# A change to a kernel

A Trainium2 kernel in raw Bass. Each change is traced through the code before it is run; then its result is given, and at the end why.

## The inputs

From the reference program:

~~~python
D_MODEL = 1024
BATCH = 1
SEQ = 512
DEPTH = 1
DEC_BATCH = 1
DEC_SEQ = 64
PAST_LEN = 512
CHUNK = 64
Q_BLOCK = 128
EPS = 1e-6
SSM_HEADS = 16
SSM_HEAD_DIM = 64
SSM_INNER = SSM_HEADS * SSM_HEAD_DIM
SSM_GROUPS = 2
SSM_STATE = 128
CONV_W = 4
CONV_DIM = SSM_INNER + 2 * SSM_GROUPS * SSM_STATE
SB_HEADS = 8
SB_HEAD_DIM = 64
SB_INNER = SB_HEADS * SB_HEAD_DIM
MEM_LEN = 256
MEM_HEADS = 4
MEM_HEAD_DIM = D_MODEL // MEM_HEADS
MOE_GROUPS = 4
EXPERTS_PER_GROUP = 4
N_EXPERTS = MOE_GROUPS * EXPERTS_PER_GROUP
TOP_K_INNER = 2
D_FF_EXPERT = 512
IN_SIZES = (SSM_INNER, CONV_DIM, SSM_HEADS, SB_INNER, SB_INNER, SB_INNER, D_MODEL, D_MODEL)
IN_COLS = sum(IN_SIZES)
kernel_name = "hybrid_ssd_stickbreak_hmoe_stream_step"
~~~

The reference program's inputs, by name, type and shape:

~~~text
x_prompt: float32 [1, 512, 1024]
x_sample: float32 [1, 64, 1024]
cache_sb_k: float32 [1, 1, 512, 8, 64]
cache_sb_v: float32 [1, 1, 512, 8, 64]
state_ssm: float32 [1, 1, 16, 64, 128]
state_conv: float32 [1, 1, 3, 1536]
cache_mem_k: float32 [1, 1, 256, 4, 256]
cache_mem_v: float32 [1, 1, 256, 4, 256]
mem_prompt: float32 [1, 256, 1024]
norm_mix: float32 [1, 1024]
w_in: float32 [1, 1024, 6160]
conv_w: float32 [1, 4, 1536]
conv_b: float32 [1, 1536]
dt_bias: float32 [1, 16]
a_log: float32 [1, 16]
d_skip: float32 [1, 16]
ssm_norm: float32 [1, 1024]
w_ssm_br: float32 [1, 1024, 1024]
w_sb_br: float32 [1, 512, 1024]
w_out: float32 [1, 1024, 1024]
norm_mem_q: float32 [1, 1024]
norm_mem_kv: float32 [1, 1024]
w_mem_q: float32 [1, 1024, 1024]
w_mem_kv: float32 [1, 1024, 2048]
w_mem_o: float32 [1, 1024, 1024]
norm_ffn: float32 [1, 1024]
w_group_router: float32 [1, 1024, 4]
w_expert_router: float32 [1, 1024, 16]
w_gate_e: float32 [1, 16, 1024, 512]
w_up_e: float32 [1, 16, 1024, 512]
w_down_e: float32 [1, 16, 512, 1024]
norm_final: float32 [1024]
~~~

## The kernel

This version passes the check below. Parts that the changes do not touch are left out, as marked.

~~~python
from contextlib import ExitStack
import numpy as np
import concourse.bass as bass
from concourse import mybir
F32 = mybir.dt.float32
F32R = mybir.dt.float32r
U32 = mybir.dt.uint32
BF16 = mybir.dt.bfloat16
ACT = mybir.ActivationFunctionType
ALU = mybir.AluOpType
AX = mybir.AxisListType
P = 128
D = 1024
KD = D // P
LP, LS = 512, 64
T = LP + LS
CH = [(0, 128), (128, 128), (256, 128), (384, 128), (512, 64)]
NC_ = len(CH)
# ... lines 19 to 22 left out
NE, FF, TOPG, EPG = 16, 512, 4, 4
# ... lines 24 to 28 left out
BIG = 1.0e30
C_Z, C_X, C_DT, C_Q, C_K, C_V, C_GS, C_GB = 0, 1024, 2560, 2576, 3088, 3600, 4112, 5136
NRAW, NHI = 4, 2
WT = 2048
NMRAW, NMHI = 8, 6
NXG = 4
class Arena:
    def __init__(self, nc, words):
        self.nc, self.words, self.at, self.count = nc, words, 0, 0
        self.base = -(-nc.sbuf_base // 32) * 32
# ... lines 39 to 41 left out
    def back(self, at):
        self.at = at
    def flat(self, n, dtype=F32):
        n += -n % 8
        self.count += 1
        t = self.nc.alloc_sbuf_tensor_at(f"buf{self.count}", [P, n * (1 if dtype is F32 else 2)], dtype,
                                         offset=self.base + 4 * self.at)
        self.offset[t.name] = (self.base + 4 * self.at, n)
        self.at += n
        assert self.at <= self.words, (self.at, self.words)
        return t
    def view(self, *shape):
        return shaped(self.flat(int(np.prod(shape))), shape)
# ... lines 55 to 73 left out
def bc(ap, shape):
    return ap.to_broadcast(list(shape))
def encoder_step(nc, I, O):
    ctx = ExitStack()
    with ctx:
        sem_names = []
        def sem(name):
            assert name not in sem_names
# ... lines 82 to 84 left out
        A = Arena(nc, WORDS)
        r32 = A.rounded
        ps = ctx.enter_context(nc.psum_tensor("ps", [P, 8 * 512], F32))
        bank = lambda b, n=1: ps[:, b * 512:(b + n) * 512]
        def pair(b, np_=P):
# ... lines 90 to 96 stand in the diff
        HTH, HTH_F, HTH_END = A.guarded(KD, T)
        A.back(NC_ * D)
        HT, HT_F, HT_END = A.guarded(KD, T)
        IDENT = A.view(P)
        tsuf = A.mark()
        TSUF = A.view(P)
# ... lines 103 to 109 left out
        RI = A.view(24)
# ... lines 111 to 121 left out
        MSLOT = [A.view(WT) for _ in range(6)]
        A.back(ring)
        OSLOT = [A.view(2 * WT) for _ in range(3)]
        base = A.mark()
# ... lines 126 to 137 left out
        KR = A.view(NC_, 512)
# ... lines 139 to 146 left out
        PKR = A.view(4, 512)
# ... lines 148 to 192 left out
        at = A.mark()
# ... lines 194 to 219 left out
        late = A.mark()
# ... lines 221 to 225 left out
        OT_2 = A.view(KD, P)
# ... lines 227 to 230 left out
        XNR = A.view(NC_, D)
# ... lines 232 to 237 left out
        XG = [A.view(D) for _ in range(NXG)]
# ... lines 239 to 242 left out
        A.back(spot + NXG * D)
        GT = [A.view(KD, P) for _ in range(2)]
        GF = GT[0].rearrange("p k n -> p (k n)")
        GTH = [A.view(KD, P) for _ in range(2)]
# ... lines 247 to 257 stand in the diff
        A.back(late)
# ... lines 259 to 271 stand in the diff
        R12 = A.view(2, NC_)
        R12O = A.view(2, NC_)
        GATE = A.view(NE)
# ... lines 275 to 277 left out
        PC = A.view(NC_)
        TWO = A.half(NC_, 5)
# ... lines 280 to 285 stand in the diff
        vec_loaded = sem("vec_loaded")
        past_loaded = sem("past_loaded")
        ring_loaded = [sem(f"ring_loaded{i}") for i in range(NRAW)]
        wh_ready, wl_ready = sem("wh_ready"), sem("wl_ready")
        ah_ready, al_ready = sem("ah_ready"), sem("al_ready")
# ... lines 291 to 299 left out
        ss_ready, rl_ready, ri_ready, xn_ready, tp_psum, ht_ready = (
            sem(n) for n in ("ss_ready", "rl_ready", "ri_ready", "xn_ready", "tp_psum", "ht_ready"))
        N_A, N_G, N_I, N_F = 0, 7, 12, 17
# ... lines 303 to 311 left out
        tiles = []
        def add_tiles(w, c0, n, width=256):
# ... lines 314 to 330 left out
        W_MO = add_tiles(I["w_mem_o"][0], 0, D)
        landed, tot = [], [0] * NRAW
        for n, (parts, _) in enumerate(tiles):
# ... lines 334 to 368 left out
        A_HT, A_YSB, A_ZS, A_MG, A_MT, A_HT2, A_OT = 0, 5, 6, 14, 22, 23, 28
# ... lines 370 to 398 left out
        mo_psum, x2_ready = sem("mo_psum"), sem("x2_ready")
        half_added, two_ready = sem("half_added"), sem("two_ready")
# ... lines 401 to 412 left out
        wr_loaded, hn_stored = sem("wr_loaded"), sem("hn_stored")
        lg_psum, route, route_exp, pos_psum, g_ready, g_psum = (
            sem(n) for n in ("lg_psum", "route", "route_exp", "pos_psum", "g_ready", "g_psum"))
        route_const, idx_ready, gains_loaded = sem("route_const"), sem("idx_ready"), sem("gains_loaded")
        mring_loaded = [sem(f"mring_loaded{i}") for i in range(NMRAW)]
        xg_loaded = [sem(f"xg_loaded{i}") for i in range(NXG)]
        y_stored = [sem(f"y_stored{i}") for i in range(2)]
        (gt_psum, gt_ready, ew_used, sg_ready, he_ready, het_psum, het_ready, yo_ready) = (
            sem(n) for n in ("gt_psum", "gt_ready", "ew_used", "sg_ready", "he_ready", "het_psum", "het_ready",
                             "yo_ready"))
        fin_loaded = [sem(f"fin_loaded{i}") for i in range(2)]
# ... lines 424 to 430 stand in the diff
        U_ = 10
# ... lines 432 to 434 left out
        MO_IN = 10
# ... lines 436 to 457 left out
        def norm_banks(i, b0):
            return bank(b0 + 2 * (i % 2), 2).rearrange("p (c n) -> p c n", c=KD)
        def norm_turn(pe, i, src, n, b0):
            pe.wait_ge(xn_ready, i + 1)
            if i >= 2:
                pe.wait_ge(ht_ready, i - 1)
            for c in range(KD):
                last = nc.tensor.transpose(norm_banks(i, b0)[:, c, 0:n], src[:, c * P:(c + 1) * P], IDENT[:n, :n])
            last.then_inc(tp_psum, 1)
        def norm_gain(dve, i, gain, n, b0, dst):
            dve.wait_ge(tp_psum, i + 1)
            nc.vector.tensor_tensor(dst, norm_banks(i, b0)[:, :, 0:n], bc(gain.unsqueeze(2), [P, KD, n]),
                                    ALU.mult).then_inc(ht_ready, 1)
# ... lines 471 to 477 stand in the diff
        def go(dve, ins):
            route_count[0] += 1
            rstep(dve, route_count[0], ins)
        def router_prepare(dve):
# ... lines 482 to 484 left out
            go(dve, nc.vector.tensor_copy(IDENT_B, IDENT))
            dve.wait_ge(wr_loaded, 96)
            go(dve, nc.vector.tensor_tensor(WR, WR, bc(G_FFN.unsqueeze(2), [P, KD, 20]), ALU.mult))
# ... lines 488 to 494 stand in the diff
        def one_hot(dve, e, buf):
            nc.vector.tensor_tensor(buf, bc(IOTA.unsqueeze(1), [P, NC_, P]),
                                    bc(POSB[:, :, e:e + 1], [P, NC_, P]), ALU.is_equal).then_inc(g_ready, 1)
        def row_index(dve, e0, e1):
            slots = bank(7)[:, 5 * e0:5 * e1].rearrange("p (e n) -> p e n", n=5)
# ... lines 500 to 556 stand in the diff
            go(dve, v.tensor_scalar(DEN, EX, 1.0, None, ALU.add))
            go(dve, v.reciprocal(GA, DEN))
            go(dve, v.tensor_tensor(GA, GA, PSEL, ALU.mult))
            go(dve, v.tensor_tensor(GB_, GA, EX, ALU.mult))
# ... lines 561 to 582 left out
        def rows_step(dve, part):
# ... lines 584 to 597 left out
            else:
                token_rows(dve, S2, R2F, 1)
                v.tensor_copy(FLAG[:, 1:2].bitcast(U32), FLAG[:, 0:1]).then_inc(idx_ready, 1)
        def token_rows(dve, s_, r, i):
            v = nc.vector
            go(dve, v.tensor_tensor(TMP, POSP, s_, ALU.mult))
# ... lines 604 to 639 stand in the diff
        GROUPS = tuple((e, min(e + 2, NE)) for e in range(3, NE, 2))
        ROWS_AT = 3 + 2 * len(GROUPS) + 1
        def route_group(pe, g):
            for e in range(*GROUPS[g]):
                pe.wait_ge(g_ready, e + 1)
                last = slot_rows(pe, e, GM[e % 3], 0, 5)
            last.then_inc(g_psum, 1)
        def turn_one_hots(pe, step):
            if step == 0:
# ... lines 649 to 655 stand in the diff
                                            start=True, stop=True)
            else:
                for i in range(2):
                    last = nc.tensor.matmul(bank(7)[:, i * LS:(i + 1) * LS], GM[(NS_ + i) % 3][0:LS, 4, :], IDENT_B[0:LS, 0:LS],
# ... lines 660 to 666 stand in the diff
                nc.scalar.copy(r32(GMT[step][:, 0:LP]), bank(7)).then_inc(ht_ready, 1)
            else:
                nc.scalar.copy(r32(GMT[0][:, LP:T]), bank(7)[:, 0:LS]).then_inc(dp_psum, 1)
                nc.scalar.copy(r32(GMT[1][:, LP:T]), bank(7)[:, LS:2 * LS]).then_inc(ht_ready, 1)
        SC_BANK = (0, 2, 6, 4, 0)
        HALF = D // 2
        def spread(m, i, halves_=(0, 1), ready=None):
            t0, n = CH[m]
            for h in halves_:
                if ready:
                    nc.tensor.wait_ge(yol_ready, 2 + h)
                for y in (YOH[i], YOL[i]):
                    last = nc.tensor.matmul(bank(SC_BANK[m] + h)[:n, :], r32(GMT[i][:, t0:t0 + n]), r32(y[:, HALF * h:HALF * (h + 1)]),
                                            start=(i == 0 and y is YOH[i]), stop=(i == 1 and y is YOL[i]))
# ... lines 681 to 687 stand in the diff
            spread(0, 1, ready=True).then_inc(sc_psum, 1)
# ... lines 689 to 694 left out
        E_TILES = []
# ... lines 696 to 702 left out
        expert_tiles("w_gate_e", 0)
        for e in range(NE):
            expert_tiles("w_up_e", e)
            if e + 1 < NE:
                expert_tiles("w_gate_e", e + 1)
            expert_tiles("w_down_e", e)
        NT = len(E_TILES)
        def used(name, e):
# ... lines 711 to 720 stand in the diff
            if t >= NT:
                return
            if t >= NMHI:
                act.wait_ge(ew_used, t - NMHI + 1)
            act.wait_ge(mring_loaded[t % NMRAW], 16 * (t // NMRAW + 1))
            nc.scalar.copy(e_hi(t), e_raw(t)).then_inc(wh_ready, 1)
# ... lines 727 to 733 stand in the diff
            return A_E + (1 if e == 0 else 2 * e)
        def a_hidden(e):
            return A_E + (2 * e + 3 if e + 1 < NE else 2 * e + 2)
        def experts_sp(sp):
            sp.wait_ge(mo_psum, MO_IN + 1)
            sp.wait_ge(late_stored, 16 * 4)
# ... lines 740 to 753 stand in the diff
                sp.dma_start(e_raw(t), E_TILES[t]).then_inc(mring_loaded[t % NMRAW], 16)
                if t == 20:
                    sp.dma_start(NF, I["norm_final"].rearrange("(a d) -> a d", a=1).to_broadcast([P, D])).then_inc(gains_loaded, 16)
        def turn_tokens(src):
            rows = src.rearrange("t (p k) -> t k p", k=KD)
            for c in range(KD):
                last = nc.tensor.transpose(bank(0, 2)[:, c * P:(c + 1) * P], rows[:, c, :], IDENT)
            return last
# ... lines 762 to 765 left out
        def turn_hidden(he):
            rows = he.rearrange("t (p k) -> t k p", k=4)
# ... lines 768 to 770 left out
        def expert_down(het, w):
            for h in range(2):
                for c in range(4):
                    last = nc.tensor.matmul(bank(5 + h), het[:, c, :], w[:, c, 512 * h:512 * (h + 1)],
# ... lines 775 to 781 stand in the diff
                    last = nc.tensor.matmul(bank(b), r32(a[:, k, :]), w[:, i, :], start=(k == 0 and j == 0),
# ... lines 783 to 789 stand in the diff
                    for j, (a, w) in enumerate(((heth, e_hi(t)), (heth, e_lo(t)), (hetl, e_hi(t)))):
# ... lines 791 to 815 stand in the diff
                    rows("w_gate_e", e + 1, 2, 0)
# ... lines 817 to 821 left out
                if e:
                    pe.wait_ge(al_ready, a_hidden(e - 1))
# ... lines 824 to 841 left out
        def experts_act(act):
            def silu(e):
                act.wait_ge(ew_used, used("w_gate_e", e))
                if e:
                    act.wait_ge(he_ready, e)
                nc.scalar.activation(SG, bank(2), ACT.Silu).then_inc(sg_ready, 1)
            def tokens_high(e):
                act.wait_ge(gt_psum, e + 1)
# ... lines 850 to 860 stand in the diff
                t = 6 + 6 * e
                for i in range(2):
                    expert_high(act, t + i)
                act.wait_ge(het_psum, e + 1)
                if e >= 2:
                    act.wait_ge(ew_used, used("w_down_e", e - 2))
# ... lines 867 to 874 left out
                act.wait_ge(ew_used, used("w_down_e", e))
                if 2 <= e < NS_:
# ... lines 877 to 882 stand in the diff
                if e >= NS_:
                    parts = ((0, D), ) if e == NS_ else ((0, HALF), (HALF, D))
                    for c0, c1 in parts:
                        nc.scalar.activation(r32(YOH[e - NS_][:, c0:c1]), bank(5, 2)[:, c0:c1], ACT.Copy,
                                             scale=GATE[:, e:e + 1]).then_inc(yo_ready, 1)
                    continue
                nc.scalar.activation(YO[e % 2], bank(5, 2), ACT.Copy, scale=GATE[:, e:e + 1]).then_inc(yo_ready, 1)
# ... lines 890 to 894 left out
        def experts_dve(dve):
            def result_low(i):
# ... lines 897 to 899 left out
                for c0, c1 in ((0, D), ) if i == 0 else ((0, HALF), (HALF, D)):
                    if c0:
                        dve.wait_ge(yo_ready, NE + 1)
                    nc.vector.scalar_tensor_tensor(out=r32(YOL[i][:, c0:c1]), in0=bank(5, 2)[:, c0:c1],
                                                   scalar=GATE[:, NS_ + i:NS_ + i + 1], in1=r32(YOH[i][:, c0:c1]),
                                                   op0=ALU.mult, op1=ALU.subtract).then_inc(yol_ready, 1)
            def tokens_low(e):
# ... lines 907 to 916 stand in the diff
                t = 6 + 6 * e
                if e + 1 < NE:
                    tokens_low(e + 1)
                expert_low(dve, t - 1)
# ... lines 921 to 938 left out
                nc.vector.tensor_tensor(r32(HET[e % 2]), bank(4).rearrange("p (c n) -> p c n", c=4), r32(HETH[e % 2]),
                                        ALU.subtract).then_inc(al_ready, 1)
# ... lines 941 to 945 left out
        def experts_pool(pool):
# ... lines 947 to 958 stand in the diff
            eng.wait_ge(idx_ready, ROWS_AT)
# ... lines 960 to 1031 left out
        def moe_sp(sp):
# ... lines 1033 to 1039 left out
            for m, (t0, n) in enumerate(CH):
                sp.wait_ge(fin_ready, m + 1)
                dst = O["y_prompt"][0, t0:t0 + n, :] if m < 4 else O["y_sample"][0]
                out_dma(sp, dst, X[:n, m, :], hn_stored)
        def moe_pool(pool):
            pool.wait_ge(mo_psum, MO_IN + 1)
# ... lines 1046 to 1060 stand in the diff
                pool.wait_ge(y_stored[i], 16 * (NS_ // 2))
            pool.wait_ge(rows_added[0], 16)
            pool.wait_ge(gt_psum, NE)
# ... lines 1064 to 1071 left out
        def add_rows(pool, rows, index, done):
            for i in range(2):
                for m, (t0, n) in enumerate(CH):
                    if i or done:
                        pool.wait_ge(rows_added[m], ROWS_BASE[m] + done + 16 * i)
                    pool.indirect_dma_start(X[:n, m, :], None, rows,
# ... lines 1078 to 1089 stand in the diff
            exp_and_ln()
            for m, (_, n) in enumerate(CH):
                act.wait_ge(x3_ready, m + 1)
                norm_stat(N_F + m, X[:n, m, :], n, SQ2)
# ... lines 1094 to 1237 left out
        def heads_out(e):
            m, hh = divmod(e, 2)
            t0, n = CH[m]
            k = slice(4 * hh, 4 * hh + 4)
            rows = bank(4 + hh).rearrange("p (k n) -> p k n", k=4)[:, :, 0:n]
# ... lines 1243 to 1253 left out
        def mo_bank(i):
            return 6 + i % 2 if i < MO_IN else i % 3
# ... lines 1256 to 1454 left out
        def _(dve):
# ... lines 1456 to 1464 left out
            def tokens_low(m):
                t0, n = CH[m]
                act_low(dve, A_HT + m + 1, HT[:, :, t0:t0 + n], HTH[:, :, t0:t0 + n])
# ... lines 1468 to 1718 left out
            for t in range(8):
# ... lines 1720 to 1723 left out
                if 1 <= t < NC_ + 1:
                    t0, n = CH[t - 1]
                    norm_gain(dve, N_G + t - 1, G_MQ, n, 4, HT[:, :, t0:t0 + n])
                if 2 <= t < NC_ + 2:
                    t0, n = CH[t - 2]
# ... lines 1729 to 1770 left out
            def ffn_scale(m):
                n = CH[m][1]
                dve.wait_ge(ri_ready, N_I + m + 1)
                if m == 0:
                    dve.wait_ge(gains_loaded, 16)
                nc.vector.scalar_tensor_tensor(out=XNR[:n, m, :], in0=X[:n, m, :], scalar=RI[:n, N_I + m:N_I + m + 1],
                                               in1=GF[:n, :], op0=ALU.mult, op1=ALU.mult).then_inc(xn_ready, 1)
            def ffn_gain(m):
# ... lines 1779 to 1784 stand in the diff
            mo_add(12)
            logits_out(dve, 0)
            ffn_gain(1)
# ... lines 1788 to 1791 left out
            ffn_gain(2)
            ffn_scale(1)
# ... lines 1794 to 1809 stand in the diff
                for j, (a, b) in enumerate(((sh, mh), (sh, ml), (sl, mh))):
# ... lines 1811 to 1818 left out
        def rproj(b, n, m, high, low):
# ... lines 1820 to 1827 stand in the diff
                    both()
                nc.tensor.matmul(bank(b)[0:LS, 0:256], r32(high_low[:, k, 0:LS]), w_lo(n)[:, k, :], start=False, stop=False)
                if k:
                    last = both()
            return last
        @block.tensor
        def _(pe):
            pe.wait_ge(consts, 6)
            def turn(i):
                norm_turn(pe, i, XN[i % 2][:srcA[i][1], :], srcA[i][1], 0)
# ... lines 1838 to 1870 left out
            for b in range(9):
                if b >= 4:
                    pe.wait_ge(kt_ready, b - 3)
                rows = KR[:, b, :] if b < 4 else PKR[:, b - 4, :] if b < 8 else KR[:, 4, :]
# ... lines 1875 to 2145 left out
            def mscores(a):
                m, h = divmod(a, 4)
                t0, n = CH[m]
# ... lines 2149 to 2155 left out
            def mvalues(a):
# ... lines 2157 to 2160 left out
                if h % 2 == 0 and e >= 2:
                    pe.wait_ge(al_ready, A_OT + e - 1)
                for dc in range(2):
                    f = h * MHD + dc * P
                    o = ((h % 2) * 2 + dc) * P
                    for kc in range(2):
                        vv = MKV[:, kc, D + f:D + f + P] if m < 4 else MC[:, 1, kc, f:f + P]
                        last = nc.tensor.matmul(bank(4 + h // 2)[:, o:o + n], vv, PT[a % 4][:, kc, 0:n],
# ... lines 2169 to 2175 stand in the diff
                if t == 0:
                    pe.wait_ge(al_ready, A_OT + 2 * (m + 1))
                if i == 0:
                    pe.wait_ge(q_ready, Q_MEM + 16)
                if i >= 2:
                    pe.wait_ge(x2_ready, i - 1 if i <= MO_IN else i - 2)
# ... lines 2182 to 2188 stand in the diff
                    mscores(a + 1)
                if a < len(Q_FILL):
# ... lines 2191 to 2207 left out
            def turn_rows(m):
                n = CH[m][1]
                pe.wait_ge(x2_ready, 4 * (m + 1))
                pe.wait_ge(ht_ready, N_I + m - 1)
# ... lines 2212 to 2226 stand in the diff
        "w_sb_br", "w_out", "norm_mem_q", "norm_mem_kv", "w_mem_q", "w_mem_kv", "w_mem_o", "norm_ffn",
        "w_group_router", "w_expert_router", "w_gate_e", "w_up_e", "w_down_e", "norm_final"]
_OUTS = [("y_prompt", (1, LP, D)), ("y_sample", (1, LS, D)),
# ... lines 2230 to 2247 left out
~~~

## The check

Each version is built for the chip and then run in the instruction-level simulator with its race detector on. The run must end, and the outputs must be finite and agree with the reference within bounds. A version can fail by a data race, a semaphore race, a deadlock, NaN or inf, wrong values, a read of memory that it has not written, or a refusal by the build. The simulator fills memory that was never written with NaN and refuses most reads of bytes that still belong to an earlier tile.

## Change 1, to the kernel above

~~~diff
--- before.py
+++ after.py
@@ -90,7 +90,7 @@
             return bank(b, 2)[:np_].rearrange("p (h n) -> p h n", h=2)[:, :, 0:T // 2]
         def halves(ap):
             return ap.rearrange("p (h n) -> p h n", h=2)
-        hn_rows = nc.dram_tensor("hn_rows", [T, D], F32, kind="Internal").ap()
+        hn_rows = nc.dram_tensor("hn_rows", [1 + T, D], F32, kind="Internal").ap()
         y_rows = nc.dram_tensor("y_rows", [1 + NE * CAP, D], F32, kind="Internal").ap()
         X = A.view(NC_, D)
         A.back(0)
@@ -247,11 +247,12 @@
         HET = [A.view(4, P) for _ in range(2)]
         IOTA = A.half(P)
         ECAP = A.view(NE)
-        W4 = A.view(4)
+        TH = A.view(9, 4)
+        TRI = A.view(4, 4)
         TW = A.half(NC_, NE, 5)
         LG = A.view(NC_, 20)
-        MX, SM, PSEL, MA, MB, EX, DEN, GA, GB_, RF = (A.view(NC_) for _ in range(10))
-        E4, EQ, OHG, LSEL, OH1, L2, OH2 = (A.view(NC_, 4) for _ in range(7))
+        MX, SM, PSEL, MA, MB, EX, DEN, GA, GB_ = (A.view(NC_) for _ in range(9))
+        E4 = A.view(NC_, 4)
         TSTR_B, ONES_B, IDENT_B = A.half(P), A.half(P), A.half(P)
         MK = A.half(NC_, NE)
         assert A.at <= late
@@ -259,13 +260,16 @@
         A.view(NC_, D)
         YO = [A.view(D) for _ in range(2)]
         S1, S2 = A.view(NC_, NE), A.view(NC_, NE)
+        XGB = [XG[NXG - 1]] + [XG[e % NXG] for e in range(1, NE)]
         YOH, YOL = (XG[1], XG[3]), (XG[2], YO[1])
+        RA, RB_ = (GT[1].rearrange("p k n -> p (k n)")[:, 400 * i:400 * (i + 1)].rearrange("p (s k j) -> p s k j", k=4, j=4)
+                   for i in range(2))
+        RK = GT[1].rearrange("p k n -> p (k n)")[:, 800:900].rearrange("p (s k) -> p s k", k=4)
+        MM = GT[1].rearrange("p k n -> p (k n)")[:, 900:900 + 20 * NC_].rearrange("p (c s k) -> p c s k", c=NC_, k=4)
+        OH4 = GT[1].rearrange("p k n -> p (k n)")[:, 0:P]
         A.back(late)
-        NF = A.view(D)
         GM = [A.half(NC_, P) for _ in range(3)]
         POSB = A.half(NC_, NE)
-        SG, HE = A.view(FF), A.view(FF)
-        HETH = [A.view(4, P) for _ in range(2)]
         CNT = A.view(NE)
         TMP, TMP2, DW, POSP, POSM = (A.view(NC_, NE) for _ in range(5))
         R1F, R2F = A.view(NC_), A.view(NC_)
@@ -280,6 +284,11 @@
         SLOTO = A.view(5)
         GATEO = A.view(2)
         IDXO = A.view(1)
+        assert A.at <= late + 2 * D
+        A.back(late + 2 * D)
+        SG, HE = A.view(FF), A.view(FF)
+        HETH = [A.view(4, P) for _ in range(2)]
+        NF = A.view(D)
         assert A.at <= late + NC_ * D
         x_loaded = [sem(f"x_loaded{i}") for i in range(NC_)]
         mem_loaded = [sem(f"mem_loaded{i}") for i in range(2)]
@@ -424,7 +433,7 @@
         sc_psum, x3_ready, fin_ready = (sem(n) for n in ("sc_psum", "x3_ready", "fin_ready"))
         yol_ready = sem("yol_ready")
         rows_added = fin_loaded + xg_loaded[1:]
-        ROWS_BASE = [16, 0] + [16 * (NE // NXG)] * 3
+        ROWS_BASE = [16, 16] + [16 * (NE // NXG)] * 3
         KV_STORES = 4
         MIX_STORES = 8
         stored = [0]
@@ -471,7 +480,7 @@
         srcA = [(XS[:n, m, :], n) for m, (_, n) in enumerate(CH)] + [(MR[:, m, :], P) for m in range(2)]
         dstA = [HT[:, :, t0:t0 + n] for t0, n in CH] + [MT[:, :, m * P:(m + 1) * P] for m in range(2)]
         route_steps, route_count = {}, [0]
-        route_logits, route_mask, route_exps, route_slots = 6, 30, 32, 34
+        route_logits, route_mask, route_part, route_exps = 6, (15, 26), 19, 38
         def rstep(dve, n, ins):
             ins.then_inc(route, 1)
             dve.wait_ge(route, n)
@@ -488,7 +497,7 @@
         def logits_out(dve, m):
             n = CH[m][1]
             dve.wait_ge(lg_psum, m + 1)
-            assert route_count[0] == route_logits + m - 1
+            assert route_count[0] == (route_logits + m - 1 if m < NC_ - 1 else route_part)
             dve.wait_ge(ri_ready, N_I + m + 1)
             go(dve, nc.vector.tensor_scalar(LG[:n, m, :], bank(3)[:n, 32 * m:32 * m + 20],
                                             RI[:n, N_I + m:N_I + m + 1], None, ALU.mult))
@@ -500,57 +509,79 @@
             go(dve, nc.vector.tensor_copy(TMP2[:, 0, e0:e1], slots[:, :, 0]))
             nc.vector.scalar_tensor_tensor(out=IDX.bitcast(U32)[:, e0:e1], in0=TMP2[:, 0, e0:e1], scalar=float(P),
                                            in1=slots[:, :, 1], op0=ALU.mult, op1=ALU.add).then_inc(idx_ready, 1)
+        def g4(a):
+            return a.rearrange("p c (g k) -> p c g k", g=4)
+        def expert_ranks(c0, c1):
+            return RK[:, 5 * c0:5 * c1].rearrange("p (c s) k -> p c s k", s=5)
+        def rank(dve, c0, c1):
+            v = nc.vector
+            m, n = c1 - c0, 5 * (c1 - c0)
+            lg = LG[:, c0:c1, :].rearrange("p c (s k) -> p (c s) k", k=4)
+            a, b, r = RA[:, 5 * c0:5 * c1], RB_[:, 5 * c0:5 * c1], expert_ranks(c0, c1)
+            go(dve, v.tensor_tensor(a, bc(lg.unsqueeze(2), [P, n, 4, 4]), bc(lg.unsqueeze(3), [P, n, 4, 4]), ALU.is_ge))
+            go(dve, v.tensor_tensor(a, a, bc(TRI.unsqueeze(1), [P, n, 4, 4]), ALU.mult))
+            go(dve, v.tensor_tensor(b, a, a.rearrange("p s k j -> p s j k"), ALU.subtract))
+            go(dve, v.tensor_reduce(RK[:, 5 * c0:5 * c1], b, AX.X, ALU.add))
+            flat = lambda t: t.rearrange("p c s k -> p c (s k)")
+            go(dve, v.tensor_tensor(flat(MM[:, c0:c1]), flat(r), bc(TH[:, 0:5].rearrange("p s k -> p (s k)").unsqueeze(1), [P, m, 20]),
+                                    ALU.is_lt))
+            go(dve, v.tensor_tensor(g4(MK[:, c0:c1]), MM[:, c0:c1, 1:5], bc(MM[:, c0:c1, 0].unsqueeze(3), [P, m, 4, 4]), ALU.mult))
+            assert route_count[0] == route_mask[c0 > 0]
+        def positions(dve, c0, c1):
+            v = nc.vector
+            dve.wait_ge(pos_psum, 1 + (c0 > 0))
+            pos = bank(7)[:, 128:208].rearrange("p (c e) -> p c e", c=NC_)
+            go(dve, v.scalar_tensor_tensor(out=POSM[:, c0:c1], in0=pos[:, c0:c1], scalar=1.0, in1=MK[:, c0:c1],
+                                           op0=ALU.add, op1=ALU.mult))
+        def positions_half(dve, c0, c1):
+            go(dve, nc.vector.tensor_scalar(POSB[:, c0:c1], POSM[:, c0:c1], -1.0, float(P), ALU.add, ALU.min))
+        def one_hot_part(e, c0, c1):
+            return nc.vector.tensor_tensor(GM[e][:, c0:c1], bc(IOTA.unsqueeze(1), [P, c1 - c0, P]),
+                                           bc(POSB[:, c0:c1, e:e + 1], [P, c1 - c0, P]), ALU.is_equal)
+        def route_first(dve):
+            dve.wait_ge(route_const, 5)
+            rank(dve, 0, NC_ - 1)
+        def slots_first(dve):
+            dve.wait_ge(hn_stored, 16 * (NC_ - 1))
+            positions(dve, 0, NC_ - 1)
+            positions_half(dve, 0, NC_ - 1)
+            one_hot_part(0, 0, NC_ - 1).then_inc(g_ready, 1)
+        def index_first(dve):
+            dve.wait_ge(g_psum, 1)
+            row_index(dve, 0, 1)
+            for e in (1, 2):
+                one_hot_part(e, 0, NC_ - 1)
+        def gain_part(c0, c1):
+            return nc.vector.tensor_tensor(XNR[:LS, 4, c0:c1], X[:LS, 4, c0:c1], GF[:LS, c0:c1], ALU.mult)
         def route_dve(dve):
             v = nc.vector
-            b3 = lambda a: bc(a.unsqueeze(2), [P, NC_, 4])
-            g4 = lambda a: a.rearrange("p c (g k) -> p c g k", g=4)
-            of_k = lambda a: bc(a.unsqueeze(2), [P, NC_, 4, 4])
-            of_g = lambda a: bc(a.unsqueeze(3), [P, NC_, 4, 4])
             logits_out(dve, NC_ - 1)
+            rank(dve, NC_ - 1, NC_)
+            positions(dve, NC_ - 1, NC_)
+            v.scalar_tensor_tensor(out=OH4[:LS], in0=IOTA[:LS], scalar=1.0, in1=bc(POSM[:LS, 4, 0:1], [LS, P]),
+                                   op0=ALU.add, op1=ALU.is_equal).then_inc(g_ready, 1)
+            positions_half(dve, NC_ - 1, NC_)
+            for e in range(3):
+                last = one_hot_part(e, NC_ - 1, NC_)
+            last.then_inc(g_ready, 1)
             lgg, le = LG[:, :, 0:4], LG[:, :, 4:20]
-            dve.wait_ge(route_const, 5)
-            def first_largest(eq, oh):
-                go(dve, v.tensor_tensor(eq, eq, bc(W4.unsqueeze(1), [P, NC_, 4]), ALU.mult))
-                go(dve, v.tensor_reduce(RF, eq, AX.X, ALU.max))
-                go(dve, v.tensor_tensor(oh, eq, b3(RF), ALU.is_equal))
+            r = expert_ranks(0, NC_)
+            go(dve, v.tensor_tensor(S1, r[:, :, 1:5].rearrange("p c s k -> p c (s k)"),
+                                    bc(TH[:, 5:9].rearrange("p s k -> p (s k)").unsqueeze(1), [P, NC_, NE]), ALU.is_lt))
+            go(dve, v.tensor_tensor(g4(S1), g4(S1), bc(MM[:, :, 0].unsqueeze(3), [P, NC_, 4, 4]), ALU.mult))
+            go(dve, v.tensor_tensor(S2, MK, S1, ALU.subtract))
+            go(dve, v.tensor_tensor(TMP, le, S1, ALU.mult))
+            go(dve, v.tensor_reduce(MA, TMP, AX.X, ALU.add))
+            go(dve, v.tensor_tensor(TMP, le, S2, ALU.mult))
+            go(dve, v.tensor_reduce(MB, TMP, AX.X, ALU.add))
+            go(dve, v.tensor_tensor(EX, MB, MA, ALU.subtract))
             go(dve, v.tensor_reduce(MX, lgg, AX.X, ALU.max))
-            go(dve, v.tensor_tensor(EQ, lgg, b3(MX), ALU.is_equal))
-            first_largest(EQ, OHG)
-            go(dve, v.tensor_tensor(g4(S1), g4(le), of_g(OHG), ALU.mult))
-            go(dve, v.tensor_reduce(LSEL, S1.rearrange("p c (g k) -> p c k g", g=4), AX.X, ALU.add))
-            go(dve, v.tensor_reduce(MA, LSEL, AX.X, ALU.max))
-            go(dve, v.tensor_tensor(EQ, LSEL, b3(MA), ALU.is_equal))
-            first_largest(EQ, OH1)
-            go(dve, v.scalar_tensor_tensor(out=L2, in0=OH1, scalar=-BIG, in1=LSEL, op0=ALU.mult, op1=ALU.add))
-            go(dve, v.tensor_reduce(MB, L2, AX.X, ALU.max))
-            go(dve, v.tensor_tensor(EQ, L2, b3(MB), ALU.is_equal))
-            first_largest(EQ, OH2)
-            go(dve, v.tensor_tensor(EQ, OH1, OH2, ALU.add))
-            go(dve, v.tensor_tensor(g4(MK), of_k(EQ), of_g(OHG), ALU.mult))
-            assert route_count[0] == route_mask
-            go(dve, v.tensor_tensor(E4, lgg, b3(MX), ALU.subtract))
-            go(dve, v.tensor_tensor(EX, MB, MA, ALU.subtract))
-            assert route_count[0] == route_exps
-            dve.wait_ge(hn_stored, 16 * NC_)
-            dve.wait_ge(tp_psum, N_I + NC_)
-            dve.wait_ge(pos_psum, 1)
-            pos = bank(7)[:, 128:208].rearrange("p (c e) -> p c e", c=NC_)
-            go(dve, v.scalar_tensor_tensor(out=POSM, in0=pos, scalar=1.0, in1=MK, op0=ALU.add, op1=ALU.mult))
-            go(dve, v.tensor_scalar(POSB, POSM, -1.0, float(P), ALU.add, ALU.min))
-            assert route_count[0] == route_slots
-            one_hot(dve, 0, GM[0])
-            dve.wait_ge(g_psum, 1)
-            row_index(dve, 0, 1)
-            one_hot(dve, 1, GM[1])
-            one_hot(dve, 2, GM[2])
+            go(dve, v.tensor_tensor(E4, lgg, bc(MX.unsqueeze(2), [P, NC_, 4]), ALU.subtract))
+            assert route_count[0] == route_exps, route_count
             dve.wait_ge(g_psum, 2)
             row_index(dve, 1, 3)
         def gate_columns(dve):
             v = nc.vector
-            g4 = lambda a: a.rearrange("p c (g k) -> p c g k", g=4)
-            of_g = lambda a: bc(a.unsqueeze(3), [P, NC_, 4, 4])
-            for s_, oh in ((S1, OH1), (S2, OH2)):
-                go(dve, v.tensor_tensor(g4(s_), bc(oh.unsqueeze(2), [P, NC_, 4, 4]), of_g(OHG), ALU.mult))
             dve.wait_ge(route_exp, 2)
             go(dve, v.tensor_reduce(SM, E4, AX.X, ALU.add))
             go(dve, v.reciprocal(PSEL, SM))
@@ -604,36 +635,54 @@
             go(dve, v.tensor_reduce(r, TMP, AX.X, ALU.add))
             go(dve, v.scalar_tensor_tensor(out=R12[:, i, :].bitcast(U32), in0=r, scalar=NS_ * P + 0.5, in1=r, op0=ALU.is_lt, op1=ALU.mult))
             go(dve, v.scalar_tensor_tensor(out=R12O[:, i, :].bitcast(U32), in0=r, scalar=NE * P + 0.5, in1=r, op0=ALU.is_gt, op1=ALU.mult))
-        def router_scores(pe, m):
+        def router_scores(pe, m, k0=0, k1=KD):
             t0, n = CH[m]
-            pe.wait_ge(route, route_logits + m - 1)
-            pe.wait_ge(ht_ready, N_I + m + 1)
-            for k in range(KD):
+            if k0 == 0:
+                pe.wait_ge(route, route_logits + m - 1)
+            pe.wait_ge(ht_ready, N_I + m + 1 + (k0 > 0))
+            for k in range(k0, k1):
                 last = nc.tensor.matmul(bank(3)[:n, 32 * m:32 * m + 20], HT[:, k, t0:t0 + n], WR[:, k, :],
                                         start=(k == 0), stop=(k == KD - 1))
-            last.then_inc(lg_psum, 1)
-        def slot_rows(pe, e, buf, c0, c1):
-            for c in range(NC_):
+            if k1 == KD:
+                last.then_inc(lg_psum, 1)
+        def slot_rows(pe, e, buf, c0, c1, chunks=NC_):
+            for c in range(chunks):
                 last = nc.tensor.matmul(bank(7)[:, 5 * e + c0:5 * e + c1], buf[0:CH[c][1], c, :],
-                                        TW[0:CH[c][1], c, e, c0:c1], start=(c == 0), stop=(c == NC_ - 1))
+                                        TW[0:CH[c][1], c, e, c0:c1], start=(c == 0), stop=(c == chunks - 1))
             return last
-        def route_pe(pe):
-            router_scores(pe, NC_ - 1)
-            pe.wait_ge(route, route_mask)
-            for c in range(NC_ + 1):
+        def count_before(pe, c0, c1):
+            pe.wait_ge(route, route_mask[c0 > 0])
+            for c in range(c0, c1):
                 for c2 in range(min(c + 1, NC_)):
                     n = CH[c2][1]
                     last = nc.tensor.matmul(bank(7)[:, 128 + 16 * c:144 + 16 * c], (TSTR_B if c2 == c else ONES_B)[0:n, :],
                                             MK[0:n, c2, :], start=(c2 == 0), stop=(c2 == min(c, NC_ - 1)))
             last.then_inc(pos_psum, 1)
+        def slots_early(pe):
             pe.wait_ge(g_ready, 1)
-            slot_rows(pe, 0, GM[0], 0, 2).then_inc(g_psum, 1)
+            slot_rows(pe, 0, GM[0], 0, 2, NC_ - 1).then_inc(g_psum, 1)
+        def first_tokens(pe):
+            pe.wait_ge(xg_loaded[0], 16)
+            pe.wait_ge(xn_ready, N_I + NC_)
+            pe.wait_ge(g_ready, 2)
+            gathered = XGB[0].rearrange("t (p k) -> t k p", k=KD)
+            late_rows = YO[0][0:LS].rearrange("t (p k) -> t k p", k=KD)
+            for c in range(KD):
+                o = bank(0, 2)[:, c * P:(c + 1) * P]
+                nc.tensor.matmul(o, gathered[:, c, :], IDENT, start=True, stop=False)
+                last = nc.tensor.matmul(o, late_rows[:, c, :], OH4[0:LS], start=False, stop=True)
+                if c == 3:
+                    last.then_inc(pos_psum, 1)
+            last.then_inc(gt_psum, 1)
+        def route_pe(pe):
+            count_before(pe, NC_ - 1, NC_ + 1)
+            first_tokens(pe)
             pe.wait_ge(g_ready, 3)
             slot_rows(pe, 1, GM[1], 0, 2)
             slot_rows(pe, 2, GM[2], 0, 2).then_inc(g_psum, 1)
-            pe.wait_ge(idx_ready, 2)
         def route_gates(pe):
             pe.wait_ge(route, route_steps["gates"])
+            pe.wait_ge(idx_ready, 2)
             for e in range(3):
                 last = slot_rows(pe, e, GM[e], 2, 5)
             last.then_inc(g_psum, 1)
@@ -649,7 +698,7 @@
                 pe.wait_ge(g_ready, NE)
                 pe.wait_ge(idx_ready, ROWS_AT)
             else:
-                pe.wait_ge(ht_ready, N_F + step)
+                pe.wait_ge(ht_ready, N_F + 1 + step)
             if step < 2:
                 for c in range(4):
                     last = nc.tensor.matmul(bank(7)[:, c * P:(c + 1) * P], GM[(NS_ + step) % 3][:, c, :], IDENT_B,
@@ -660,7 +709,7 @@
                                             start=True, stop=True)
             last.then_inc(tp_psum, 1)
         def one_hots_out(step):
-            nc.scalar.wait_ge(tp_psum, N_F + step + 1)
+            nc.scalar.wait_ge(tp_psum, N_F + step + 2)
             if step == 0:
                 nc.scalar.wait_ge(fin_loaded[0], 16)
             if step < 2:
@@ -681,7 +730,7 @@
             return last
         def spread_first(pe, m):
             if m == 0:
-                pe.wait_ge(ht_ready, N_F + 3)
+                pe.wait_ge(ht_ready, N_F + 4)
                 pe.wait_ge(yol_ready, 1)
             spread(m, 0)
         def spread_pe(pe):
@@ -711,10 +760,13 @@
             return first_half[name, e] + 2
         def e_view(buf, t):
             return buf.rearrange("p (k f) -> p k f", k=E_TILES[t].shape[1])
+        E_RAW = [MSLOT[i] for i in (1, 2, 3, 0, 8, 9, 10, 11)]
+        E_HIGH = [MSLOT[i] for i in (6, 7, 12, 13, 4, 5)]
+        WHOLE = 4
         def e_raw(t):
-            return e_view(MSLOT[t % NMRAW], t)
+            return e_view(E_RAW[t % NMRAW], t)
         def e_hi(t):
-            return r32(e_view(MSLOT[NMRAW + t % NMHI], t))
+            return r32(e_view(E_HIGH[t % NMHI], t))
         def e_lo(t):
             return r32(e_raw(t))
         def expert_high(act, t):
@@ -727,7 +779,7 @@
         def expert_low(dve, t):
             if t >= NT:
                 return
-            dve.wait_ge(wh_ready, len(tiles) + t + 1)
+            dve.wait_ge(wh_ready, len(tiles) + t + 1 - WHOLE)
             nc.vector.tensor_tensor(e_lo(t), e_raw(t), e_hi(t), ALU.subtract).then_inc(wl_ready, 1)
         A_E = A_OT + 2 * NC_
         def a_tokens(e):
@@ -740,14 +792,14 @@
             sp.dma_start(GF, I["norm_ffn"].to_broadcast([P, D])).then_inc(gains_loaded, 16)
             for m, (t0, n) in enumerate(CH):
                 if m == NC_ - 1:
-                    sp.wait_ge(mo_psum, 4 * NC_)
-                    for t in range(2):
+                    for t in range(4):
+                        sp.wait_ge(mo_psum, 4 * NC_ - 3 + t)
                         sp.dma_start(e_raw(t), E_TILES[t]).then_inc(mring_loaded[t], 16)
                 sp.wait_ge(xn_ready, N_I + m + 1)
-                sp.dma_start(hn_rows[t0:t0 + n, :], XNR[:n, m, :]).then_inc(hn_stored, 16)
-            for t in range(2, NT):
+                rows = XNR[:n, m, :] if m < NC_ - 1 else YO[0][:n, :]
+                sp.dma_start(hn_rows[1 + t0:1 + t0 + n, :], rows).then_inc(hn_stored, 16)
+            for t in range(4, NT):
                 if t == 4:
-                    sp.wait_ge(ht_ready, N_I + NC_)
                     sp.wait_ge(xg_loaded[0], 16)
                 if t >= NMRAW:
                     sp.wait_ge(ew_used, t - NMRAW + 1)
@@ -775,7 +827,7 @@
                                             start=(c == 0), stop=(c == 3))
             return last
         def half_rows(pe, t, b, gth, gtl, h):
-            pe.wait_ge(wl_ready, len(tiles) + t + 1)
+            pe.wait_ge(wl_ready, len(tiles) + t + 1 - WHOLE)
             for i in range(4):
                 k = 4 * h + i
                 for j, (a, w) in enumerate(((gth, e_hi(t)), (gth, e_lo(t)), (gtl, e_hi(t)))):
@@ -783,7 +835,7 @@
                                             stop=(k == KD - 1 and j == 2))
             last.then_inc(ew_used, 1)
         def half_down(pe, t, heth, hetl, h):
-            pe.wait_ge(wl_ready, len(tiles) + t + 1)
+            pe.wait_ge(wl_ready, len(tiles) + t + 1 - WHOLE)
             for c in range(2):
                 for i in range(2):
                     k = 2 * h + i
@@ -791,25 +843,35 @@
                         last = nc.tensor.matmul(bank(5 + c), r32(a[:, k, :]), w[:, i, 512 * c:512 * (c + 1)],
                                                 start=(k == 0 and j == 0), stop=(k == 3 and j == 2))
             last.then_inc(ew_used, 1)
+        def whole_rows(pe, t, b, h):
+            pe.wait_ge(mring_loaded[t], 16)
+            for i in range(4):
+                k = 4 * h + i
+                last = nc.tensor.matmul(bank(b), GT[0][:, k, :], e_raw(t)[:, i, :], start=(k == 0), stop=(k == KD - 1))
+            last.then_inc(ew_used, 1)
         def experts_pe(pe):
             def turn(e):
                 pe.wait_ge(xg_loaded[e % NXG], 16 * (e // NXG + 1))
                 if e:
                     pe.wait_ge(al_ready, a_tokens(e - 1))
-                turn_tokens(XG[e % NXG]).then_inc(gt_psum, 1)
+                turn_tokens(XGB[e]).then_inc(gt_psum, 1)
             def rows(name, e, b, h):
                 half_rows(pe, first_half[name, e] + h, b, GTH[e % 2], GT[e % 2], h)
-            turn(0)
+            pe.wait_ge(ah_ready, a_tokens(0))
+            whole_rows(pe, 0, 2, 0)
             pe.wait_ge(al_ready, a_tokens(0))
-            rows("w_gate_e", 0, 2, 0)
-            rows("w_gate_e", 0, 2, 1)
+            whole_rows(pe, 1, 2, 1)
             for e in range(NE):
+                if e == 0:
+                    whole_rows(pe, 2, 3, 0)
                 if e + 1 < NE:
                     turn(e + 1)
-                if e:
+                if e == 0:
+                    whole_rows(pe, 3, 3, 1)
+                else:
                     pe.wait_ge(he_ready, e)
-                rows("w_up_e", e, 3, 0)
-                rows("w_up_e", e, 3, 1)
+                    rows("w_up_e", e, 3, 0)
+                    rows("w_up_e", e, 3, 1)
                 if e + 1 < NE:
                     pe.wait_ge(al_ready, a_tokens(e + 1))
                     pe.wait_ge(sg_ready, e + 1)
@@ -850,11 +912,10 @@
                 if e >= 2:
                     act.wait_ge(ew_used, used("w_up_e", e - 2))
                 act_high(GTH[e % 2], bank(0, 2).rearrange("p (c n) -> p c n", c=KD))
-            tokens_high(0)
             expert_high(act, 4)
+            expert_high(act, 5)
             silu(0)
             tokens_high(1)
-            expert_high(act, 5)
             for e in range(NE):
                 if 1 <= e < NE - 1:
                     tokens_high(e + 1)
@@ -877,6 +938,7 @@
                     act.wait_ge(y_stored[e % 2], 16 * (e // 2))
                 if e == 0:
                     act.wait_ge(idx_ready, 3)
+                    act.wait_ge(hn_stored, 16 * NC_)
                 for g, (e0, _) in enumerate(GROUPS):
                     if e == e0:
                         act.wait_ge(idx_ready, 5 + 2 * g)
@@ -907,10 +969,6 @@
                 dve.wait_ge(ah_ready, a_tokens(e))
                 nc.vector.tensor_tensor(r32(GT[e % 2]), bank(0, 2).rearrange("p (c n) -> p c n", c=KD), r32(GTH[e % 2]),
                                         ALU.subtract).then_inc(al_ready, 1)
-            expert_low(dve, 1)
-            expert_low(dve, 2)
-            tokens_low(0)
-            expert_low(dve, 3)
             gate_columns(dve)
             expert_low(dve, 4)
             for e in range(NE):
@@ -947,12 +1005,18 @@
             for e in range(NE):
                 if e < 2:
                     pool.wait_ge(idx_ready, e + 1)
+                if e == 0:
+                    pool.wait_ge(rows_added[1], 16)
+                if e == 1:
+                    pool.wait_ge(hn_stored, 16 * NC_)
                 for g, (e0, _) in enumerate(GROUPS):
                     if e == e0:
                         pool.wait_ge(idx_ready, 4 + 2 * g)
+                if e == NXG - 1:
+                    pool.wait_ge(gt_psum, 1)
                 if e >= NXG:
                     pool.wait_ge(gt_psum, e - NXG + 1)
-                pool.indirect_dma_start(XG[e % NXG], None, hn_rows,
+                pool.indirect_dma_start(XGB[e], None, hn_rows,
                                         bass.IndirectOffsetOnAxis(ap=IDX.bitcast(U32)[:, e:e + 1], axis=0)
                                         ).then_inc(xg_loaded[e % NXG], 16)
         def slots_needed(eng):
@@ -1046,15 +1110,21 @@
             pool.iota(IOTA, [[1, P]], base=0, channel_multiplier=0, allow_small_or_imprecise_dtypes=True).then_inc(route_const, 1)
             pool.iota(ECAP, [[P, NE]], base=1, channel_multiplier=0, allow_small_or_imprecise_dtypes=True).then_inc(route_const, 1)
             for i in range(4):
-                last = pool.memset(W4[:, i:i + 1], float(8 >> i))
+                if i:
+                    pool.memset(TRI[:, i, 0:i], 1.0)
+                pool.memset(TRI[:, i, i:4], 0.0)
+                pool.memset(TH[:, 0, i:i + 1], float(i - 2))
+                pool.memset(TH[:, 5:9, i], float(i - 2))
+                last = pool.memset(TH[:, 1:5, i], float(i - 1))
             last.then_inc(route_const, 1)
             pool.memset(TSUF[0:8, :], 0.0).then_inc(route_const, 1)
             for c in range(NC_):
                 pool.memset(TW[:, c, :, 0], float(c))
-            pool.iota(TW[:, :, :, 1], [[0, NC_], [0, NE]], base=0, channel_multiplier=1,
+            pool.iota(TW[:, :, :, 1], [[0, NC_], [0, NE]], base=1, channel_multiplier=1,
                       allow_small_or_imprecise_dtypes=True).then_inc(route_const, 1)
             pool.wait_ge(route_const, 5)
             pool.dma_start(y_rows[0:1, :].rearrange("a (p n) -> (a p) n", p=8), TSUF[0:8, :]).then_inc(rows_added[0], 16)
+            pool.dma_start(hn_rows[0:1, :].rearrange("a (p n) -> (a p) n", p=8), TSUF[0:8, :]).then_inc(rows_added[1], 16)
             experts_pool(pool)
             pool.wait_ge(idx_ready, ROWS_AT)
             for i in range(2):
@@ -1078,12 +1148,17 @@
                                             bass.IndirectOffsetOnAxis(ap=index.bitcast(U32)[:n, i, m:m + 1], axis=0),
                                             compute_op=ALU.add).then_inc(rows_added[m], 16)
         def moe_act(act):
-            for t in range(4):
-                expert_high(act, t)
+            act.wait_ge(route, route_part)
+            act.wait_ge(ri_ready, N_I + NC_)
+            act.wait_ge(xn_ready, N_I + NC_ - 1)
+            nc.scalar.activation(YO[0][0:LS, :], XNR[:LS, 4, :], ACT.Copy, scale=RI[:LS, N_I + 4:N_I + 5]).then_inc(xn_ready, 1)
+            act.wait_ge(pos_psum, 3)
+            nc.scalar.copy(GT[0][:, 0:4, :], bank(0).rearrange("p (c n) -> p c n", c=4)).then_inc(ah_ready, 1)
+            act.wait_ge(gt_psum, 1)
+            nc.scalar.copy(GT[0][:, 4:8, :], bank(1).rearrange("p (c n) -> p c n", c=4)).then_inc(al_ready, 1)
             act.wait_ge(route, route_exps)
             nc.scalar.activation(E4, E4, ACT.Exp).then_inc(route_exp, 1)
             nc.scalar.activation(EX, EX, ACT.Exp).then_inc(route_exp, 1)
-            act.wait_ge(idx_ready, 2)
             count = experts_act(act)
             act.wait_ge(y_stored[0], 16 * (NS_ // 2))
             overflow(act, overflow_act, count)
@@ -1779,6 +1854,11 @@
                 t0, n = CH[m]
                 dve.wait_ge(tp_psum, N_I + m + 1)
                 nc.vector.tensor_copy(HT[:, :, t0:t0 + n], norm_banks(N_I + m, 4)[:, :, 0:n]).then_inc(ht_ready, 1)
+            def ffn_gain_part(h):
+                t0, n = CH[4]
+                dve.wait_ge(tp_psum, N_I + 5 + h)
+                nc.vector.tensor_copy(HT[:, 4 * h:4 * h + 4, t0:t0 + n],
+                                      norm_banks(N_I + 4, 4)[:, 4 * h:4 * h + 4, 0:n]).then_inc(ht_ready, 1)
             mo_add(10)
             mo_add(11)
             ffn_gain(0)
@@ -1794,16 +1874,20 @@
             mo_add(15)
             logits_out(dve, 2)
             ffn_scale(2)
+            ffn_gain(3)
             mo_add(16)
+            ffn_scale(3)
+            logits_out(dve, 3)
+            route_first(dve)
             mo_add(17)
+            gain_part(0, 512)
+            slots_first(dve)
             mo_add(18)
-            ffn_gain(3)
-            ffn_scale(3)
+            index_first(dve)
+            ffn_gain_part(0)
             mo_add(19)
-            logits_out(dve, NC_ - 2)
-            ffn_gain(NC_ - 1)
-            ffn_scale(NC_ - 1)
-            expert_low(dve, 0)
+            go(dve, gain_part(512, D))
+            ffn_gain_part(1)
             moe_dve(dve)
         def passes(out, parts):
             for k, ((sh, sl), (mh, ml)) in enumerate(parts):
@@ -1820,8 +1904,11 @@
             st = lambda flat, k: r32(flat[:, k * T + m * P:k * T + m * P + P])
             return passes(bank(b)[:, 0:256], [((st(high, k), st(low, k)), (w_hi(n)[:, k, :], w_lo(n)[:, k, :]))
                                               for k in range(KD)])
-        def rproj_last(b, n, high_low):
+        def rproj_last(b, n, high_low, between=()):
             for k in range(KD):
+                for at, do in between:
+                    if at == k:
+                        do()
                 both = lambda: nc.tensor.matmul(bank(b)[:, 0:256], r32(high_low[:, k, :]), w_hi(n)[:, k, :],
                                                 start=(k == 0), stop=(k == KD - 1))
                 if k == 0:
@@ -2169,7 +2256,7 @@
                                                 start=(kc == 0), stop=(kc == 1))
                 if h % 2:
                     last.then_inc(ot_psum, 1)
-            def mem_rows(i):
+            def mem_rows(i, between=()):
                 m, t = divmod(i, 4)
                 if m == 0:
                     pe.wait_ge(wl_ready, W_MO + t + 1)
@@ -2182,7 +2269,7 @@
                 if m < NC_ - 1:
                     rproj(mo_bank(i), W_MO + t, m, OTH_F, OT_F).then_inc(mo_psum, 1)
                 else:
-                    rproj_last(mo_bank(i), W_MO + t, OT_2).then_inc(mo_psum, 1)
+                    rproj_last(mo_bank(i), W_MO + t, OT_2, between).then_inc(mo_psum, 1)
             mscores(0)
             for a in range(STEPS):
                 if a + 1 < STEPS:
@@ -2212,15 +2299,34 @@
                 for c in range(KD):
                     last = nc.tensor.transpose(norm_banks(N_I + m, 4)[:, c, 0:n], X[:n, m, c * P:(c + 1) * P], IDENT[:n, :n])
                 last.then_inc(tp_psum, 1)
-            for i in range(MO_IN, 4 * NC_):
-                mem_rows(i)
-                if i == 10:
-                    pe.wait_ge(al_ready, A_OT + 2 * NC_)
-                if i in (10, 11, 13, 17):
-                    turn_rows((10, 11, 13, 17).index(i))
-                if i in (12, 13, 15, 18):
-                    router_scores(pe, (12, 13, 15, 18).index(i))
-            turn_rows(NC_ - 1)
+            def turn_last(h):
+                pe.wait_ge(x2_ready, 4 * NC_ - 2 + 2 * h)
+                pe.wait_ge(ht_ready, N_I + 3)
+                for c in range(4 * h, 4 * h + 4):
+                    last = nc.tensor.transpose(norm_banks(N_I + 4, 4)[:, c, 0:LS], X[:LS, 4, c * P:(c + 1) * P], IDENT[:LS, :LS])
+                last.then_inc(tp_psum, 1)
+            mem_rows(10)
+            pe.wait_ge(al_ready, A_OT + 2 * NC_)
+            turn_rows(0)
+            mem_rows(11)
+            turn_rows(1)
+            mem_rows(12)
+            router_scores(pe, 0)
+            mem_rows(13)
+            turn_rows(2)
+            router_scores(pe, 1)
+            mem_rows(14)
+            mem_rows(15)
+            router_scores(pe, 2)
+            mem_rows(16, [(4, lambda: turn_rows(3))])
+            router_scores(pe, 3)
+            mem_rows(17)
+            mem_rows(18, [(4, lambda: count_before(pe, 0, NC_ - 1))])
+            turn_last(0)
+            mem_rows(19, [(2, lambda: slots_early(pe))])
+            router_scores(pe, 4, 0, 4)
+            turn_last(1)
+            router_scores(pe, 4, 4, KD)
             moe_pe(pe)
 _INS = ["x_prompt", "x_sample", "cache_sb_k", "cache_sb_v", "state_ssm", "state_conv", "cache_mem_k", "cache_mem_v",
         "mem_prompt", "norm_mix", "w_in", "conv_w", "conv_b", "dt_bias", "a_log", "d_skip", "ssm_norm", "w_ssm_br",
~~~

### Trace

1. The diff, hunk by hunk.
 - `hn_rows` gains a row 0; `W4`, `EQ`, `OHG`, `LSEL`, `OH1`, `L2`, `OH2`, `RF` go; `TH` [9,4] and `TRI` [4,4] come.
 - `XGB[0]` is `XG[3]`; `RA`, `RB_`, `RK`, `MM`, `OH4` are views of `GT[1]`; `NF`, `SG`, `HE`, `HETH` move to `late + 2*D`.
 - `ROWS_BASE[1]` becomes 16; the route constants change.
 - Routing is split into chunks 0..3 and chunk 4 (`rank`, `positions`, one-hot parts).
 - PE: `router_scores` in halves, `count_before`, `slots_early`, `first_tokens`.
 - `ht_ready` and `tp_psum` thresholds of `turn_one_hots`, `one_hots_out`, `spread_first` rise by one.
 - `E_RAW` and `E_HIGH` remap `MSLOT`; `WHOLE = 4` tiles skip the split.
 - SP, Pool, ACT and DVE orders change; `mem_rows` takes `between`.

2. Route step counts. The prepare stage leaves `route_logits - 1` = 5 steps before `logits_out(0)`, whose assert asks 6+0-1 = 5. Logits 0..3 bring 9. `rank` has six `go` calls, giving 15 = `route_mask[0]`. `slots_first` adds two, 17. `go(dve, gain_part(512, D))` makes 18. The assert in `logits_out(4)` asks `route_part` = 19 before its own `go`. The count must be settled: `positions` has one `go` (16), `positions_half` one (17), `index_first` calls `row_index(dve, 0, 1)`, whose printed part has `go(dve, nc.vector.tensor_copy(TMP2...))` (18), and then the gain is 19. It agrees. After logits 20, `rank` gives 26 = `route_mask[1]`. `positions` 27, `positions_half` 28, then S1 29, g4(S1) 30, S2 31, TMP 32, MA 33, TMP 34, MB 35, EX 36, MX 37, E4 38 = `route_exps`. The asserts hold.

3. Does `router_scores` wait correctly? For m = 4, `route` >= 9 and `ht_ready` >= N_I+5, then N_I+6. `ffn_gain` 0..3 make N_I+4 and the two parts add two. So `ht_ready` ends one higher, as does `tp_psum`: turns 0..3 four, `turn_last` two. The +1 thresholds follow. `turn_last(1)` comes after `router_scores(pe, 4, 0, 4)`; DVE `ffn_gain_part(0)` needs only `turn_last(0)`. Banks: `norm_banks(16,4)` is banks 4,5; half 0 is columns 0..3 of 128, bank 4, half 1 bank 5. DVE reads bank 4 and PE writes bank 5; no collision.

4. Does `turn_last(0)` read X columns 0..511 after adds 16 and 17? It waits `x2_ready` 18, then 20. `gain_part(0,512)` follows `mo_add(17)` on DVE and `gain_part(512, D)` follows `mo_add(19)`. Is a same-engine wait needed? The Trainium skill says a same-engine DVE read just after a write can be stale without a semaphore. `gain_part(0,512)` directly follows `mo_add(17)`, and `gain_part(512,D)` follows `ffn_gain_part(0)`, then `mo_add(19)`. `mo_add`'s body is left out; `ffn_scale(m)` has the same issue but waits `ri_ready`, which is ACT's statistic after the adds. Here nothing printed waits on `x2_ready` by DVE. However whole-row flow order on DVE is strict FIFO, and many printed same-engine pairs go unwaited: `positions_half` is `go`d, while `one_hot_part` only reads what a `go` has finished. `route_dve` `last = one_hot_part` writes GM from finished POSB. The kernel's style uses `rstep` between dependent routing steps, so its author treats such pairs as a hazard for the race detector.

5. Who orders `gain_part(0, 512)` against `mo_add(17)`? The lines are `mo_add(17)`, `gain_part(0, 512)`, `slots_first(dve)`. The write is `X[:LS,4,256:512]`, the read `X[:LS,4,0:512]`. `mo_add` internally waits `mo_psum`, then adds and increments `x2_ready`; no printed line shows a wait on its own `x2_ready`. The analogous old case, `ffn_scale(4)` after `mo_add(19)`, was closed by `ri_ready`. Whether `mo_add` closes with a self-wait is in left-out lines. Passing code offers another instance: `ffn_scale(0)` needs RI, so it says nothing. The suspicion stays open rather than proved; the printed example of an un-`go`ed pair is needed. `rows_step` has `v.tensor_copy(FLAG...)` after `token_rows`, which `go`s. In `row_index` the second instruction reads TMP2 after a `go`. `ffn_gain` has no pair.

6. `gain_part(0,512)` has no increment. Its reader is ACT, `act.wait_ge(route, route_part)`: `route` 19 comes from `gain_part(512, D)`, later in the same DVE queue, but the first part finished long before, with several `go` completions between. `GF` is `GT[0]`; ACT then writes `GT[0]` after `pos_psum` 3, after `xn_ready` and `route` 19, so reads of GF are over. `xn_ready`: `ffn_scale` 0..3 give N_I+4 = `N_I + NC_ - 1`, ACT makes N_I+5, and PE waits `N_I + NC_`.

7. `pos_psum`: `count_before(0,4)` 1, `count_before(4,6)` 2, `first_tokens` at c = 3 gives 3. Bank 7 has row slots (columns 0..79) and counts at 128 up. `slots_early` writes after `g_ready` 1, itself after DVE's read of positions; DVE `row_index(0,1)` waits `g_psum` 1. `count_before(4,6)` waits `route` 26, past that read. PE's `count_before(4..)` follows DVE's reads; its c = 4, 5 with chunks c2 <= 4 reads MK. No bank conflict.

8. `g_ready`: `slots_first` 1, `OH4` 2, one-hot set 3, matching the old total of three. `index_first` writes GM[1], GM[2] parts 0..3; later parts are chunk 4. `slots_early` uses only chunks 0..3 of GM[0]. Index of expert 0 without a chunk-4 token: slots sum zero, and row 0 of `hn_rows` is the zero row, TW[.,1] being base 1. The chunk-4 token enters by `OH4`. `OH4` compares IOTA+1 with POSM, so unselected tokens (0) match nothing.

9. `OH4` is `GT[1]` columns 0..127, where `RA` starts at 0. RA is last read by `rank`'s subtract, finished by `go`. RA reach: 25*16 = 400, RB 800, RK 800..899, MM 900..999; within 1024. Expert 1's `tokens_low(1)` overwrites GT[1] after S1 etc. on DVE, in order, and `al_ready` later. PE's OH4 read precedes turn(1). `OH4` is not r32 while `GT` is F32; plain fp32 matmul. `IDENT` likewise.

10. `RA[:, 5*c0:5*c1]` for c0 = 4 writes 20..24. `MM[64:,4]` for LS rows reads LG of uninitialised rows 64..127? The old code also computed LG over all P; an initialiser there must be in left-out lines, and PE uses only `0:n`. `TMP` over all P reads `le`; same.
 `POSM[:, 4]` on all P reads PSUM 128+64..: matmul at c = 4 has output 128 partitions, written.
 `GT[1]` first write versus earlier owners: `rank(0..3)` runs before `mo_add(17)`; `GT` is at `spot + NXG*D` after `late`. Who else lives there? `GF = GT[0]` was already loaded at that time (`mo_psum` MO_IN+1, `late_stored`), and `IOTA`, `TW`, `LG` lie past it, already written by then.

11. Is `XG[3]` or `YO[0]` live early? ACT writes `YO[0]`, which begins after `spot`-region X space at a left-out mark; SP's old wait guarded nothing for it. `XG` gather into `XG[3]` waits `idx_ready` 1. `E_RAW[0..3]` = MSLOT 1,2,3,0, loaded after `mo_psum` 17..20: W_MO tiles 0..3 are released one by one as `mem_rows(16..19)` finish. `MSLOT` needs 14 entries, as before. Tiles 4..7 in `E_RAW` 8..11 wait `xg_loaded[0]`; the `ht_ready` wait is removed, and whether MSLOT 8..11 overlay HT or OT is in left-out lines. `xg_loaded[0]` implies `idx_ready` 1, which does not imply the chunk-4 `HT` reads, but MSLOT 8..13 were previously slots used from tile 8 or as high tiles (NMRAW+t%6 = 8..13).

12. `E_HIGH[4],[5]` = MSLOT 4, 5. First user tile 4: `4 % 6` = 4. ACT waits only `mring_loaded[4]`. Old tiles 4,5 raw used these slots after `ht_ready` N_I+5; ACT now follows `gt_psum` 1 and PE order past `router_scores`. `wh_ready`: tile 4 makes len+1, waited as len+4+1-4. `ew_used` for t >= 6: t-5, consistent with whole tiles incrementing.

13. Deadlock check. ACT `ah_ready` a_tokens(0) from the first copy, `al_ready` from the second copy. Bank 0 copy runs while PE writes bank 1: clean. Expert 3 gather waits `gt_psum` 1 before overwriting `XG[3]`, and `xg_loaded[0]` counts XGB[0] as 16, e=4 as 32; XGB[4] = XG[0] unused before. `xg_loaded[3]` e = 3 is 16. `rows_added[1]` is `fin_loaded[1]`, base 16 accounts for the zero row. In `hn_stored`, DVE waits 64 for bank release before gather; Pool's gather 0 comes after `idx_ready` 1, thus `hn_stored` 64. On SP, chunk 3's store comes before m = 4's waits, so 64 is reachable. The store of chunk 4 waits `xn_ready` 17 from ACT, needing `route` 19; no cycle.
 `hn_stored` at 64 counts the first four stores only, since the fifth issues after ACT's step, which needs `route` 19, past DVE's wait. Pool waits 80 at e = 1.

14. Weighing. The counts, banks and semaphore values traced agree. The riskiest access is `gain_part` reading X behind `mo_add` on DVE; no printed line shows a fault certain there, since `mo_add` is left out. The second is MSLOT 8..11, loaded without the old `ht_ready` wait. The forecast is a pass, with a data race as the residual risk. For the new access of `GT[0]` over `GF`, `act.wait_ge(route, route_part)` closes it.

Verdict before the run: it passes the check (chance of passing: 62 in 100).

### Result

The version failed with a data race.

~~~text
RaceCondition: Single-core race (core 0)
READ(buf1_49) without proper synchronization with prior op WRITE(buf1_49) which is DVE instruction #573, but this READ is only synchronized with DVE instructions through #572.
Prior Instruction I-4185 : DVE TensorTensor wait:S[half_added]>=6 out=[dt.float32@buf1_49_set+4352:[[5120, 64], [1, 256]]] in=[dt.float32@buf1_49_set+4352:[[5120, 64], [1, 256]], dt.float32@ps_set+263168:[[4096, 64], [1, 256]]] op=AluOpType.add  update:S[x2_ready]++1
Current Instruction I-4186 : DVE TensorTensor out=[dt.float32@buf132_182_set+4096:[[5120, 64], [1, 512]]] in=[dt.float32@buf1_49_set+4096:[[5120, 64], [1, 512]], dt.float32@buf147_197_set:[[1024, 64], [1, 512]]] op=AluOpType.mult 
~~~

## Trying a fix

Steps 4 and 5 raised it: DVE #573, I-4185, is `mo_add(17)`, and I-4186, `gain_part(0, 512)`, is ordered only through #572. A wait for `x2_ready` 18 supplies the order; `gain_part(512, D)` behind `mo_add(19)` needs 20.

~~~diff
--- before.py
+++ after.py
@@ -1881,4 +1881,5 @@
             route_first(dve)
             mo_add(17)
+            dve.wait_ge(x2_ready, 18)
             gain_part(0, 512)
             slots_first(dve)
@@ -1887,4 +1888,5 @@
             ffn_gain_part(0)
             mo_add(19)
+            dve.wait_ge(x2_ready, 20)
             go(dve, gain_part(512, D))
             ffn_gain_part(1)
~~~

The adds count one `x2_ready` each, as `turn_last` assumes with 18 and 20, so each wait covers every add that wrote its half. Both counts come from adds earlier in the DVE queue, so no cycle arises, and `route` keeps its count of 19. The residual risk is a second fault hidden behind this one, chiefly in the reused slots of `MSLOT` or the space at `late`; a pass is more likely. Chance of passing: 77 in 100.

The patched version passed the check.

The run confirms that waits on `x2_ready` 18 and 20 close the reported race and that none hid behind it in the simulator; the patched version was not run on a chip. The patch cures the fault: each read now follows completion of the adds that wrote its columns. It keeps the whole change, and DVE only waits for its own adds. The second wait was not tested alone. That each add counts one rests partly on the left-out `mo_add`.

## Why change 1 failed

The rule comes from the message and from the Trainium skill's VectorE page: queue order and the DRAIN do not make a same-engine read-after-write safe, and the check asks for a wait that follows the write's completion. Before the change, `ffn_scale(NC_ - 1)` read this chunk of `X` only behind waits on `tp_psum` and `ri_ready`; the first follows `turn_rows`, which waited for `x2_ready` 20. The change moved the reported read ahead of both.

Whether a chip would be harmed is unclear: the skill reports stale reads of a just-written tail, but this read first passes over 256 older columns.

The trace in hindsight. Steps 4 and 5 found the pair, with the right columns and the right skill rule. Step 4 then leaned on "DVE is strict FIFO", which orders issue but does not make the written data visible, and step 14 turned the open suspicion into a pass. Step 4 also claimed that many same-engine pairs go unwaited, yet the examples it gives are closed by a `go`.

The printed `gain_part` was a bare `tensor_tensor` with no wait, and the next `go` came only after `gain_part(0, 512)`.

Step 11 misstates MSLOT 8 to 13. The old `e_hi` used `NMRAW + t % NMHI`, so they were high slots from tile 0, and never raw slots "from tile 8". Step 10 places `GT` after `late`, but the printed `assert A.at <= late` keeps it below. Step 11 also puts `YO[0]` at a left-out mark; the printed `A.back(late)` and `A.view(NC_, D)` place it at `late + NC_ * D`. Step 13 speaks of a bank release, but `hn_stored` counts DMA stores from SBUF rows, which hold no PSUM bank.

To carry over. When a change moves a VectorE read up to directly follow a VectorE write of the same bytes, look for a wait before the read that follows the write's completion: on the write's own semaphore, or on one raised only after it, as `tp_psum` was in the old code. FIFO issue and the DRAIN do not supply it.
